# Chained-quad scheduling extended to the even output projection, with a delayed operand split, reordered loads and a reworked final sum of squares

A Trainium2 kernel in Tile, reviewed for correctness before it was run.

## The reference

~~~python
import jax, jax.numpy as jnp
from jax import lax
import numpy as np
D_MODEL = 1024
BATCH = 1
SEQ = 1024
DEPTH = 2
GRID_W = 64
CTX_LEN = 256
W_CONV = D_MODEL
W_LRU = D_MODEL
W_EVEN = W_CONV + W_LRU
N_LRU_HEADS = 8
LRU_HEAD_DIM = W_LRU // N_LRU_HEADS
CONV_WIDTH = 31
CONV_PAD = (15, 15)
SHORT_CONV_WIDTH = 4
SHORT_CONV_PAD = (2, 1)
LRU_C = 8.0
W_POOL = 2 * D_MODEL
POOL_WINDOWS = (2, 4, 8, 16)
N_POOL_GROUPS = len(POOL_WINDOWS)
POOL_GROUP_DIM = W_POOL // N_POOL_GROUPS
N_EVEN = (DEPTH + 1) // 2
N_ODD = DEPTH // 2
RMS_EPS = 1e-6
LN_EPS = 1e-5
kernel_name = "hybrid_conv_rglru_pool_prefix_dit"
def rmsnorm(x, g):
    xf = x.astype(jnp.float32)
    y = xf * lax.rsqrt(jnp.mean(xf * xf, axis=-1, keepdims=True) + RMS_EPS)
    return (y * g.astype(jnp.float32)).astype(x.dtype)
def layernorm(x, g, b):
    xf = x.astype(jnp.float32)
    mu = jnp.mean(xf, axis=-1, keepdims=True)
    var = jnp.mean(jnp.square(xf - mu), axis=-1, keepdims=True)
    y = (xf - mu) * lax.rsqrt(var + LN_EPS) * g.astype(jnp.float32) + b.astype(jnp.float32)
    return y.astype(x.dtype)
def modulate(h, shift, scale):
    return h * (1 + scale) + shift
def depthwise_conv(u, w, b, pad):
    y = lax.conv_general_dilated(
        u, w[:, None, :].astype(u.dtype), window_strides=(1,), padding=(pad,),
        dimension_numbers=("NWC", "WIO", "NWC"), feature_group_count=u.shape[-1])
    return y + b.astype(u.dtype)
def conformer_conv(va, vg, p):
    u = va * jax.nn.sigmoid(vg)
    u = depthwise_conv(u, p["conv_w"], p["conv_b"], CONV_PAD)
    return jax.nn.silu(layernorm(u, p["ln_g"], p["ln_b"]))
def lru_coeffs(u2, p):
    bn, n = u2.shape[0], u2.shape[1]
    uf = u2.astype(jnp.float32)
    uh = uf.reshape(bn, n, 2, N_LRU_HEADS, LRU_HEAD_DIM)
    gr = jnp.einsum("bnkhi,khij->bnkhj", uh, p["w_r"].astype(jnp.float32)).reshape(bn, n, 2, W_LRU)
    gi = jnp.einsum("bnkhi,khij->bnkhj", uh, p["w_i"].astype(jnp.float32)).reshape(bn, n, 2, W_LRU)
    r = jax.nn.sigmoid(gr + p["b_r"].astype(jnp.float32))
    i = jax.nn.sigmoid(gi + p["b_i"].astype(jnp.float32))
    log_a = -LRU_C * r * jax.nn.softplus(-p["lam"].astype(jnp.float32))
    a = jnp.exp(log_a)
    bx = jnp.sqrt(-jnp.expm1(2.0 * log_a)) * (i * uf)
    return a, bx
def lru_scan(a, bx, h0, with_outputs):
    def step(h, ab):
        at, bt = ab
        h = at * h + bt
        return h, (h if with_outputs else None)
    hT, hs = lax.scan(step, h0, (jnp.swapaxes(a, 0, 1), jnp.swapaxes(bx, 0, 1)))
    return hT, hs
def rglru_branch(xb, p, h0, with_outputs):
    u = depthwise_conv(xb, p["sconv_w"], p["sconv_b"], SHORT_CONV_PAD)
    u2 = jnp.stack([u, u[:, ::-1]], axis=2)
    a, bx = lru_coeffs(u2, p)
    hT, hs = lru_scan(a, bx, h0, with_outputs)
    if not with_outputs:
        return None, hT
    y = hs[:, :, 0] + hs[::-1, :, 1]
    return jnp.swapaxes(y, 0, 1).astype(xb.dtype), hT
def even_mixer(h, h0, p):
    z = h @ p["w_in"]
    va, vg, ga, xb, gb = jnp.split(
        z, [W_CONV, 2 * W_CONV, 3 * W_CONV, 3 * W_CONV + W_LRU], axis=-1)
    y_a = conformer_conv(va, vg, p) * jax.nn.silu(ga)
    y_b, hT = rglru_branch(xb, p, h0, True)
    y_b = y_b * jax.nn.silu(gb)
    return jnp.concatenate([y_a, y_b], axis=-1) @ p["w_out"], hT
def multiscale_pool(u):
    n = u.shape[1]
    uf = u.astype(jnp.float32)
    s = jnp.pad(jnp.cumsum(uf, axis=1), ((0, 0), (1, 0), (0, 0)))
    t = jnp.arange(n)
    parts = []
    for g, w in enumerate(POOL_WINDOWS):
        lo = jnp.clip(t - w // 2, 0, n)
        hi = jnp.clip(t + w // 2, 0, n)
        sg = s[:, :, g * POOL_GROUP_DIM:(g + 1) * POOL_GROUP_DIM]
        cnt = (hi - lo).astype(jnp.float32)[None, :, None]
        parts.append((sg[:, hi] - sg[:, lo]) / cnt)
    return (jnp.concatenate(parts, axis=-1) - uf).astype(u.dtype)
def odd_mixer(h, p, on_grid):
    bn, n = h.shape[0], h.shape[1]
    z = h @ p["w_in"]
    u, g = jnp.split(z, [W_POOL], axis=-1)
    if on_grid:
        rows = n // GRID_W
        d = multiscale_pool(u.reshape(bn * rows, GRID_W, W_POOL)).reshape(bn, n, W_POOL)
    else:
        d = multiscale_pool(u)
    d = d.reshape(bn, n, N_POOL_GROUPS, POOL_GROUP_DIM)
    y = jnp.einsum("bngi,gij->bngj", d, p["w_grp"]).reshape(bn, n, W_POOL) * p["scale"]
    return (y * jax.nn.silu(g)) @ p["w_out"]
def setup_inputs(seed: int = 0) -> dict:
    key = jax.random.key(seed)
    ks = jax.random.split(key, 32)
    f32 = jnp.float32
    def nrm(k, shape, s):
        return s * jax.random.normal(k, shape, f32)
    ua = jax.random.uniform(ks[20], (N_EVEN, 2, W_LRU), f32, 0.9, 0.999)
    pa = ua ** (1.0 / LRU_C)
    lam = jnp.log(pa) - jnp.log1p(-pa)
    return {
        "x": nrm(ks[0], (BATCH, SEQ, D_MODEL), 1.0),
        "c": nrm(ks[1], (BATCH, D_MODEL), 1.0),
        "ctx": nrm(ks[2], (BATCH, CTX_LEN, D_MODEL), 1.0),
        "c_ctx": nrm(ks[3], (D_MODEL,), 1.0),
        "norm_g": 1.0 + nrm(ks[4], (DEPTH, D_MODEL), 0.1),
        "mod_w": nrm(ks[5], (DEPTH, D_MODEL, 3 * D_MODEL), 0.5 * D_MODEL ** -0.5),
        "mod_b": nrm(ks[6], (DEPTH, 3 * D_MODEL), 0.02),
        "ev_w_in": nrm(ks[7], (N_EVEN, D_MODEL, 3 * W_CONV + 2 * W_LRU), D_MODEL ** -0.5),
        "ev_conv_w": nrm(ks[8], (N_EVEN, CONV_WIDTH, W_CONV), CONV_WIDTH ** -0.5),
        "ev_conv_b": nrm(ks[9], (N_EVEN, W_CONV), 0.02),
        "ev_ln_g": 1.0 + nrm(ks[10], (N_EVEN, W_CONV), 0.1),
        "ev_ln_b": nrm(ks[11], (N_EVEN, W_CONV), 0.02),
        "ev_sconv_w": nrm(ks[12], (N_EVEN, SHORT_CONV_WIDTH, W_LRU), SHORT_CONV_WIDTH ** -0.5),
        "ev_sconv_b": nrm(ks[13], (N_EVEN, W_LRU), 0.02),
        "ev_w_r": nrm(ks[14], (N_EVEN, 2, N_LRU_HEADS, LRU_HEAD_DIM, LRU_HEAD_DIM), LRU_HEAD_DIM ** -0.5),
        "ev_b_r": nrm(ks[15], (N_EVEN, 2, W_LRU), 0.02),
        "ev_w_i": nrm(ks[16], (N_EVEN, 2, N_LRU_HEADS, LRU_HEAD_DIM, LRU_HEAD_DIM), LRU_HEAD_DIM ** -0.5),
        "ev_b_i": nrm(ks[17], (N_EVEN, 2, W_LRU), 0.02),
        "ev_lam": lam,
        "ev_w_out": nrm(ks[18], (N_EVEN, W_EVEN, D_MODEL), W_EVEN ** -0.5),
        "od_w_in": nrm(ks[21], (N_ODD, D_MODEL, 2 * W_POOL), D_MODEL ** -0.5),
        "od_w_grp": nrm(ks[22], (N_ODD, N_POOL_GROUPS, POOL_GROUP_DIM, POOL_GROUP_DIM), POOL_GROUP_DIM ** -0.5),
        "od_scale": 1.0 + nrm(ks[23], (N_ODD, W_POOL), 0.1),
        "od_w_out": nrm(ks[24], (N_ODD, W_POOL, D_MODEL), W_POOL ** -0.5),
        "final_g": 1.0 + nrm(ks[25], (D_MODEL,), 0.1),
    }
def reference(x, c, ctx, c_ctx, norm_g, mod_w, mod_b,
              ev_w_in, ev_conv_w, ev_conv_b, ev_ln_g, ev_ln_b, ev_sconv_w, ev_sconv_b,
              ev_w_r, ev_b_r, ev_w_i, ev_b_i, ev_lam, ev_w_out,
              od_w_in, od_w_grp, od_scale, od_w_out, final_g):
    bn = x.shape[0]
    sc = jax.nn.silu(c)
    scc = jax.nn.silu(c_ctx)
    for l in range(DEPTH):
        ctx_out_needed = any(j % 2 == 0 for j in range(l + 1, DEPTH))
        shift, scale, gate = jnp.split(sc @ mod_w[l] + mod_b[l], 3, axis=-1)
        hx = modulate(rmsnorm(x, norm_g[l]), shift[:, None], scale[:, None])
        if ctx_out_needed or l % 2 == 0:
            shift_c, scale_c, gate_c = jnp.split(scc @ mod_w[l] + mod_b[l], 3, axis=-1)
            hc = modulate(rmsnorm(ctx, norm_g[l]), shift_c, scale_c)
        j = l // 2
        if l % 2 == 0:
            pe = {"w_in": ev_w_in[j], "conv_w": ev_conv_w[j], "conv_b": ev_conv_b[j],
                  "ln_g": ev_ln_g[j], "ln_b": ev_ln_b[j], "sconv_w": ev_sconv_w[j],
                  "sconv_b": ev_sconv_b[j], "w_r": ev_w_r[j], "b_r": ev_b_r[j],
                  "w_i": ev_w_i[j], "b_i": ev_b_i[j], "lam": ev_lam[j], "w_out": ev_w_out[j]}
            h0 = jnp.zeros((bn, 2, W_LRU), jnp.float32)
            if ctx_out_needed:
                out_c, h_ctx = even_mixer(hc, h0, pe)
            else:
                xb_c = hc @ pe["w_in"][:, 3 * W_CONV:3 * W_CONV + W_LRU]
                _, h_ctx = rglru_branch(xb_c, pe, h0, False)
            out_x, _ = even_mixer(hx, h_ctx, pe)
        else:
            po = {"w_in": od_w_in[j], "w_grp": od_w_grp[j], "scale": od_scale[j], "w_out": od_w_out[j]}
            if ctx_out_needed:
                out_c = odd_mixer(hc, po, False)
            out_x = odd_mixer(hx, po, True)
        x = x + gate[:, None] * out_x
        if ctx_out_needed:
            ctx = ctx + gate_c * out_c
    return rmsnorm(x, final_g)
_drawn_inputs = setup_inputs
def setup_inputs(seed=0):
    import zlib
    import numpy as np
    out = dict(_drawn_inputs(seed))
    spreads = {}
    factors = {'ctx': 9.584,
     'ev_conv_b': 8.0,
     'ev_ln_g': 6.256,
     'ev_ln_b': 32.485,
     'ev_b_r': 51.438,
     'ev_b_i': 25.016,
     'od_scale': 3.492}
    for name, (base, spread) in spreads.items():
        noise = np.random.default_rng([zlib.crc32(name.encode()), seed]).standard_normal(out[name].shape)
        drawn = base * np.exp(spread * noise) if base else spread * noise
        out[name] = __import__('jax').numpy.asarray(drawn.astype(out[name].dtype))
    for name, factor in factors.items():
        out[name] = (out[name] * factor).astype(out[name].dtype)
    return out
~~~

## The kernel before

This version passed the check below.

Parts that the change does not touch are left out, as marked.

~~~python
from contextlib import ExitStack, nullcontext
import numpy as np
import concourse.bass as bass
import concourse.tile as tile
from concourse import mybir
from concourse._compat import with_exitstack
F32 = mybir.dt.float32
F32R = mybir.dt.float32r
AF = mybir.ActivationFunctionType
ALU = mybir.AluOpType
PSUM = bass.MemoryType.PSUM
P = 128
S = 1024
C = 256
E = C + S
D = 1024
KT = D // P
H = 512
HALF = (slice(0, H), slice(H, S))
ROW = 64
GROUPS = (1, 3, 2, 0)
WINDOWS = tuple(2 << g for g in GROUPS)
PADW = 8
PW = ROW + 2 * PADW
NR = H // ROW
O_CONVW = 0
O_CONVB = O_CONVW + KT * 31
O_LNG = O_CONVB + KT
O_L4 = O_LNG + KT
O_SCW = O_L4 + KT
O_SCB = O_SCW + KT * 4
O_BR = O_SCB + KT
O_BI = O_BR + 2 * KT
O_LAM = O_BI + 2 * KT
O_NG = O_LAM + 2 * KT
O_MB = O_NG + 2 * KT
O_OS = O_MB + 2 * 3 * KT
O_FG = O_OS + 2 * KT
N_SM = O_FG + KT
BOPS = ("b11", "t1", "t2", "b21", "t3", "b22", "t4")
@with_exitstack
def body(ctx, tc, xT, ctxT, cc, ccol, modT, modW, win, gw, wout, wu, grp, wg, wo1, small, edge, ident, outT):
    nc = tc.nc
    mult, add, sub = ALU.mult, ALU.add, ALU.subtract
    base = ctx.enter_context(tc.tile_pool(name="base", bufs=1))
    dpool = ctx.enter_context(tc.tile_pool(name="dpool", bufs=16))
    xpool = ctx.enter_context(tc.tile_pool(name="xpool", bufs=KT))
    wpool = ctx.enter_context(tc.tile_pool(name="wpool", bufs=2))
    tpool = ctx.enter_context(tc.tile_pool(name="tpool", bufs=4))
    apool = ctx.enter_context(tc.tile_pool(name="apool", bufs=2))
    pm = ctx.enter_context(tc.tile_pool(name="pm", bufs=4, space=PSUM))
    pc = ctx.enter_context(tc.tile_pool(name="pc", bufs=1, space=PSUM))
    dram = ctx.enter_context(tc.tile_pool(name="dram", bufs=1, space=bass.MemoryType.DRAM))
    wfold = [dram.tile([4, P, KT, P], F32, tag=f"wfold{g}", name=f"wfold{g}") for g in range(4)]
    yb_raw = [dram.tile([P, S], F32, tag=f"yb_raw{j}", name=f"yb_raw{j}") for j in range(KT)]
    y_raw = [{n: dram.tile([P, 2 * S], F32, tag=f"y_{n}_{p}", name=f"y_{n}_{p}") for n in BOPS} for p in range(2)]
    x1_part = [dram.tile([P, S], F32, tag=f"x1_part{j}", name=f"x1_part{j}") for j in range(KT)]
    def dtile(name, dt=F32):
        return dpool.tile([P, S], dt, tag="d", name=name)
    def xtile(name, dt=F32):
        return xpool.tile([P, S], dt, tag="x", name=name)
    def ttile(name):
        return tpool.tile([P, H], F32, tag="t", name=name)
    def atile(name):
        return apool.tile([P, NR * PW], F32, tag="acc", name=name)
    def psum(name):
        return pm.tile([P, H], F32, tag="mm", name=name)
    def wide(name):
        return pc.tile([P, S], F32, tag="xb", name=name)
    def banks(name, n):
# ... lines 71 to 73 left out
        return [pc.tile([P, H], F32, tag=f"c{i}", name=f"{name}_{i}") for i in range(2)]
    def split(src, hi, lo, eng):
        return (nc.scalar.copy(hi, src),
                eng.tensor_tensor(out=lo, in0=src, in1=hi.bitcast(F32), op=sub))
    def held(after):
        return tc.issue_after(after.ins) if after is not None else nullcontext()
    def split_held(src, hi, lo, eng, low):
# ... lines 81 to 83 left out
    class Written:
        def __init__(self, eng):
            self.eng, self.last = eng, None
        def __getattr__(self, name):
            def run(*args, **kw):
                with ExitStack() as octx:
                    if self.last is not None:
# ... lines 91 to 102 left out
    pe = [None]
    def mm(*args, **kw):
        with ExitStack() as pctx:
            if pe[0] is not None:
# ... lines 107 to 110 left out
    def wload(src, name, eng, n=D, out=None):
        raw = wpool.tile([P, n], F32, tag="wr", name=f"wr_{name}")
        load(raw, src)
        if out is None:
            hi = wpool.tile([P, n], F32R, tag="wh", name=f"wh_{name}")
            lo = wpool.tile([P, n], F32R, tag="wl", name=f"wl_{name}")
# ... lines 117 to 132 left out
    sm = base.tile([P, N_SM], F32, name="sm")
    eg = base.tile([P, 4 * 16], F32, name="eg")
    def col(o, n=1):
        return sm[:, o : o + n]
    ones = base.tile([P, P], F32, name="ones")
    nc.vector.memset(ones, 1.0 / D)
    ones_r = base.tile([P, P], F32R, name="ones_r")
    nc.vector.tensor_copy(out=ones_r, in_=ones)
    eps_r = base.tile([P, 1], F32, name="eps_r")
    nc.vector.memset(eps_r, 1e-6)
    eps_l = base.tile([P, 1], F32, name="eps_l")
    nc.vector.memset(eps_l, 1e-5)
    tiny = base.tile([P, 1], F32, name="tiny")
    nc.vector.memset(tiny, 1e-34)
    NL = 2 * KT
    lam = col(O_LAM, NL)
    chalf = base.tile([P, NL], F32, name="chalf")
    cneg = base.tile([P, NL], F32, name="cneg")
    sa = base.tile([P, NL], F32, name="sa")
    sb = base.tile([P, NL], F32, name="sb")
    sz = base.tile([P, NL], F32, name="sz")
# ... lines 154 to 172 left out
    def row_sums(ms, accs, mm):
        for q in range(2):
            for i in range(4):
                c = (2 * i + q) % 4 * P
                mm(ms[32 * i : 32 * i + 32, q * P : (q + 1) * P], ones[:, :32], accs[i // 2][:, c : c + P],
                   start=True, stop=True, skip_group_check=True)
    def row_spread(rx, sel, parts, mm):
        for i in range(4):
            for t in range(2):
# ... lines 182 to 187 left out
    m0 = base.tile([P, 2, 3 * KT], F32, name="m0")
    a0 = base.tile([P, 2, KT], F32, name="a0")
    m1 = base.tile([P, 1, 3 * KT], F32, name="m1")
    a1 = base.tile([P, 1, KT], F32, name="a1")
# ... lines 192 to 230 left out
    EVAC = 1000
    ctpool = tc.alloc_tile_pool(name="ctpool", bufs=4)
    cpool = tc.alloc_tile_pool(name="cpool", bufs=1)
    def ctile(name, dt):
        return ctpool.tile([P, D], dt, tag="ct", name=name)
    cL = cpool.tile([P, D], F32, name="cL")
    with ExitStack() as sctx:
        fpool = sctx.enter_context(tc.tile_pool(name="fpool", bufs=5))
        gpool = sctx.enter_context(tc.tile_pool(name="gpool", bufs=7))
        spool = sctx.enter_context(tc.tile_pool(name="spool", bufs=1))
        A, V = Written(nc.scalar), Written(nc.vector)
        acc = [atile("ssq0"), atile("ssq1")]
        accc = spool.tile([P, C], F32, name="ssqc")
        ccv = spool.tile([P, KT, 2], F32, name="ccv")
        cpad = spool.tile([P, KT, 32], F32, name="cpad")
        V.memset(cpad, 0.0)
        sel = tpool.tile([P, H], F32R, tag="t", name="sel")
# ... lines 248 to 253 left out
        def g_load(n, part=slice(0, D)):
            if n not in gs:
                raws["g", n] = dtile(f"graw_{n}")
                gs[n] = [gpool.tile([P, D], F32R, tag="g", name=f"{v}_{n}") for v in ("gh", "gl")]
            load(raws["g", n][:, part], grp[n // 2, n % 2][:, part])
        def w_load(n, src=None):
            raws[n] = wpool.tile([P, D], F32, tag="wr", name=f"wr_{n}")
            load(raws[n], wu[n // 4, n % 4] if src is None else src)
        def w_tiles(n):
            if n not in ws:
                ws[n] = [wpool.tile([P, D], F32R, tag=v, name=f"{v}_{n}") for v in ("wh", "wl")]
# ... lines 265 to 284 left out
        def fold_copy(n, s):
            if s == 0:
                outs[n] = fpool.tile([P, S], F32, tag="fo", name=f"fo_{n}").rearrange("p (m s c) -> p m s c", s=2, c=P)
# ... lines 288 to 421 left out
        parts = tpool.tile([P, 2, 2 * P], F32R, tag="t", name="hl_x")
# ... lines 423 to 564 left out
    def gate_dot(m, raw):
        vec(nc.vector.scalar_tensor_tensor, out=raw, in0=raw, scalar=1.0, in1=cL,
            op0=mult, op1=mult, accum_out=m0[:, 0, m : m + 1])
    def on(eng, f, *args, **kw):
        with ExitStack() as octx:
            if eng in last:
                octx.enter_context(tc.issue_after(last[eng].ins))
            last[eng] = f(*args, **kw)
        return last[eng]
    def act(*args, **kw):
        return on("act", nc.scalar.activation, *args, **kw)
    def cast(dst, src):
        return on("act", nc.scalar.copy, dst, src)
    def gp(*args, **kw):
        return on("pool", nc.gpsimd.tensor_tensor, *args, **kw)
    def mm3_fixed(ps, w, xs, cols):
# ... lines 581 to 591 left out
    def raw_load(src, name):
        raw = wpool.tile([P, D], F32, tag="wr", name=f"wr_{name}")
        nc.sync.dma_start(raw, src)
        return raw
    def raw_split(raw, name):
        hi = wpool.tile([P, D], F32R, tag="wh", name=f"wh_{name}")
        lo = wpool.tile([P, D], F32R, tag="wl", name=f"wl_{name}")
# ... lines 599 to 602 left out
    NT = 15
    wsum = base.tile([P, KT, NT], F32, name="wsum")
    taps = col(O_CONVW, KT * 31).rearrange("p (j k) -> p j k", k=31)
    nc.vector.tensor_tensor(out=wsum, in0=taps[:, :, 0 : 2 * NT : 2], in1=taps[:, :, 1 : 2 * NT : 2], op=add)
    edges = base.tile([P, KT], F32, name="edges")
    edge_junk = base.tile([P, 8], F32, name="edge_junk")
# ... lines 609 to 659 left out
    NSPREAD = 5
# ... lines 661 to 693 left out
    with ExitStack() as actx:
        upool = actx.enter_context(tc.tile_pool(name="upool", bufs=4, reuse_waits="tile"))
        lpool = actx.enter_context(tc.tile_pool(name="lpool", bufs=1))
        L = [lpool.tile([P, E], F32, tag=f"l{i}", name=f"l{i}") for i in range(6)]
        def utile(name, dt=F32):
            return upool.tile([P, E], dt, tag="u", name=name)
# ... lines 700 to 761 left out
        for j in range(KT):
# ... lines 763 to 769 left out
            if state is None:
                ctx_split()
                decay_exp()
                wva = [wpool.tile([P, D], F32R, tag=v, name=f"{v}_va0") for v in ("wh", "wl")]
# ... lines 774 to 798 left out
            gwh, gwl = [tpool.tile([P, H], F32R, tag="t", name=f"w{n}_gw{j}") for n in "hl"]
            raw = wpool.tile([P, H], F32, tag="wr", name=f"wr_gw{j}")
# ... lines 801 to 903 left out
        hi = wpool.tile([P, D], F32R, tag="wh", name="wh_gb4")
        lo = wpool.tile([P, D], F32R, tag="wl", name="wl_gb4")
# ... lines 906 to 913 left out
    vpool = ctx.enter_context(tc.tile_pool(name="vpool", bufs=2, reuse_waits="tile"))
    d2pool = ctx.enter_context(tc.tile_pool(name="d2pool", bufs=16, reuse_waits="tile"))
    def d2tile(name, dt=F32):
        return d2pool.tile([P, S], dt, tag="d2", name=name)
    hpool = ctx.enter_context(tc.tile_pool(name="hpool", bufs=1))
    m1p = hpool.tile([P, 2 * KT, 2], F32, name="m1p")
    cH = hpool.tile([P, H], F32, tag="cH", name="cH")
    def vtile(name):
        return vpool.tile([P, H], F32, tag="v", name=name)
    KH = KT // 2
    def operand(ops, name, alloc, x):
# ... lines 925 to 927 left out
        ops[name] = halves(hi), halves(lo)
    def split_op(ops, name, i, src):
        hi, lo = ops[name]
        return split(src, hi[i], lo[i], nc.vector)
    def block_sums(b11, b12, b21, b22, t3, eng, whole=True):
        eng.tensor_tensor(out=t3, in0=b22, in1=b12, op=sub)
        eng.tensor_tensor(out=b12, in0=b12, in1=b11, op=sub)
# ... lines 935 to 938 left out
    loaded, parted, subbed = [None], [], [None]
    def wquad(*args, mid=None, **kw):
        ops = {}
        for _ in wquad_steps(ops, *args, **kw):
# ... lines 943 to 945 left out
    def wquad_steps(ops, src, name, ring, late=False, hold=None):
        raw = []
        for i in range(2):
            r = wpool.tile([P, D], F32, tag="wr", name=f"wr_{name}_{i}")
# ... lines 950 to 976 left out
        if not late:
            ops[4] = op(a22, 4)
    def prod(ps, w, op, first, last):
        xh, xl = op
        for k in range(KH):
# ... lines 982 to 987 left out
        return mm
    def quad(w, name, ops, put, ahead=None, tied=False, mid=None, pend=None):
        p1, p2, p3, p4, p5, p6, p7 = w
        a, c, b = psum(f"qa_{name}"), psum(f"qc_{name}"), psum(f"qb_{name}")
# ... lines 992 to 1028 left out
    ended_ = [None]
    def keep_part(parts, name, i, x):
        parts[i] = ttile(f"s{i}_{name}")
        kept_[0] = nc.scalar.copy(parts[i], x)
    kept_ = [None]
    def wr_tile(name):
        return wpool.tile([P, D], F32, tag="wr", name=name)
# ... lines 1036 to 1076 left out
    def mean_parts(acc_, name):
        hi, lo = [tpool.tile([P, H], F32R, tag="t", name=f"{n}_{name}") for n in ("mh", "ml")]
        cast(hi, acc_)
        vec(nc.vector.tensor_tensor, out=lo, in0=acc_, in1=hi.bitcast(F32), op=sub)
        return hi, lo
    def mean(ps, parts):
        for n, v in enumerate(parts):
            on("pe", nc.tensor.matmul, ps, ones_r, v, start=(n == 0), stop=(n == 1))
    def ln_mean(h, parts):
        lnmu[h], lnsq[h] = banks(f"mu{h}", h)
        mean(lnmu[h], parts)
# ... lines 1088 to 1100 left out
    lnrt, lnr = {}, {}
    def ln_root(h, parts):
        ps, lnr[h] = banks(f"ms_ln{h}", h)
        mean(ps, parts)
# ... lines 1105 to 1154 left out
    def ga_evict(j, h):
        v = us[j][:, HALF[h]]
        vec(nc.vector.tensor_tensor, out=v, in0=v, in1=gaps[j, h], op=mult)
    for n, j in enumerate((0, KH)):
        for h in range(2):
            ga_product(j, gws[2 * KT + n], h)
            if (n, h) == (0, 1):
                ln_root(1, lnparts)
    for h in range(2):
        ga_silu(0, h)
        ln_scale(h)
        for j in (0, KH, 1, KH + 1, 2, KH + 2, 3, KH + 3):
            ln_silu(j, h)
        ga_evict(0, h)
    for h in range(2):
        ga_silu(KH, h)
        ga_evict(KH, h)
    fixed[0] = False
    def mod_halves():
        for q in range(2):
            load_c(0, cH, HALF[q])
            for k in range(KT):
                for n in (k, KT + k):
                    raw = ttile(f"mod1_{n}_{q}")
                    nc.sync.dma_start(raw, modT[1, n, :, HALF[q]])
                    nc.vector.scalar_tensor_tensor(out=raw, in0=raw, scalar=1.0, in1=cH, op0=mult, op1=mult,
                                                   accum_out=m1p[:, n, q : q + 1])
# ... lines 1182 to 1190 left out
    def ring_w(name):
        nonlocal ring_n
        tag = ("wh", "wl", "d", "d")[ring_n % 4]
        ring_n += 1
        return dtile(name, F32R) if tag == "d" else wpool.tile([P, D], F32R, tag=tag, name=name)
    def wo_weights(m):
        return wquad([wout[m + i, 0] for i in range(2)], f"woa{m}", ring_w)
    wo_ops = {}
    wo_steps = wquad_steps(wo_ops, [wout[i, 0] for i in range(2)], "woa0", ring_w)
    ya = {}
    for name in BOPS[:4]:
        operand(ya, name, d2tile, "ya")
    kept = {name: [] for name in BOPS[4:]}
    for i in range(KH):
        (b11, b12), (b21, b22) = [[us[j][:, h] for h in HALF] for j in (i, KH + i)]
        t1, t2, t3, t4 = b11, ttile(f"yat2_{i}"), b12, b21
        for j in (i, KH + i):
            if i:
                w = wload(win[2 * KT + j], f"ga{j}", nc.gpsimd)
            if j == KT - 1:
                next(wo_steps)
            for h in range(2):
                if i:
                    ps = psum(f"ga{j}_{h}")
                    mm3(ps, w, (hh, hl), HALF[h])
                    nc.scalar.activation(ps, ps, AF.Silu)
                    v = us[j][:, HALF[h]]
                    nc.vector.tensor_tensor(out=v, in0=v, in1=ps, op=mult)
                if h == 0:
                    split_op(ya, "b11" if j == i else "b21", i, us[j][:, HALF[0]])
            if j == i:
                nc.vector.tensor_tensor(out=t1, in0=b12, in1=b11, op=sub)
                split_op(ya, "t1", i, t1)
        nc.vector.tensor_tensor(out=t2, in0=b22, in1=t1, op=sub)
        t2_low = split_op(ya, "t2", i, t2)[1]
        nc.vector.tensor_tensor(out=t3, in0=b22, in1=b12, op=sub)
        nc.vector.tensor_tensor(out=t4, in0=b21, in1=t2, op=sub)
        for name, v in zip(BOPS[4:], (t3, b22, t4)):
            kept[name].append(v)
        for _ in range((4, 6, 0, 0)[i]):
            next(mods)
    all_of(wo_steps)
    w0 = tuple(wo_ops[n] for n in range(1, 8))
    for name in BOPS[4:]:
        operand(ya, name, dtile, "ya")
        with tc.issue_after(t2_low.ins):
            for i in range(KH):
                split_op(ya, name, i, kept[name][i])
    x1 = [None] * KT
    squared, added = [None], [None]
    nacc = [atile("n1acc0"), atile("n1acc1")]
    def square_acc(acc_, v, first, name):
        if first:
            nc.scalar.activation(acc_, v, AF.Square)
        else:
            q = ttile(name)[:, : v.shape[-1]]
            squared[0] = nc.scalar.activation(q, v, AF.Square)
            added[0] = nc.vector.tensor_tensor(out=acc_, in0=acc_, in1=q, op=add)
    def woa(m, w, ahead):
        for q in range(2):
            x1[m + q] = xtile(f"x1_{m + q}")
        def put(i, h, x, part):
            v, dr = x1[m + i][:, HALF[h]], x1_part[m + i][:, HALF[h]]
            if part != 1:
                nc.sync.dma_start(v, dr)
            nc.vector.scalar_tensor_tensor(out=v, in0=x, scalar=m0[:, 0, 2 * KT + m + i : 2 * KT + m + i + 1],
                                           in1=v, op0=mult, op1=add)
            if part != 0:
                if m < KT - 4 or (m == KT - 4 and (i, h) == (0, 0)):
                    nc.sync.dma_start(dr, v)
                else:
                    late.append((dr, v))
                    if wlate:
                        late_stores()
                square_acc(nacc[h][:, :H], v, (m, i) == (0, h), f"n1q{m}_{i}_{h}")
        return quad(w, f"woa{m}", ya, put, ahead, m == KT - 2)
    late, wlate, g2, w2 = [], [], [], []
    def late_stores():
        while late:
            with tc.issue_after(wlate[0].ins):
                nc.sync.dma_start(*late.pop(0))
    W2 = [None, None, dtile, dtile]
    def w_raw(g, kp, out, eng=nc.gpsimd, low=None):
        raw = wpool.tile([P, D], F32, tag="wr", name=f"wr_wu_{g}_{kp}")
        d = nc.sync.dma_start(raw, wu[g, kp])
        if out is None:
            hi, lo = [wpool.tile([P, D], F32R, tag=v, name=f"{v}_wu_{g}_{kp}") for v in ("wh", "wl")]
# ... lines 1278 to 1281 left out
    def woa_ahead(m):
# ... lines 1283 to 1285 left out
        if m == KT - 4:
            sel2.append(hpool.tile([P, H], F32R, tag="cH", name="sel2"))
            selector(sel2[0], nc.gpsimd)
        if m == KT - 2:
            with ExitStack() as octx:
                for v in parted:
                    octx.enter_context(tc.issue_after(v.ins))
                g2.append(fold_in(2, d2tile, d2tile))
                octx.enter_context(tc.issue_after(graws[2].ins))
                for kp in range(2):
                    d, w_ = w_raw(2, kp, W2[kp], nc.vector)
                    w2.append(w_)
            wlate.append(d)
            late_stores()
        return w
    sel2 = []
    for m in range(0, KT, 2):
        w0 = woa(m, w0, lambda: woa_ahead(m))
    dsh = hpool.tile([P, KH], F32, name="dsh")
    nc.vector.tensor_tensor(out=dsh, in0=m1[:, 0, KH:KT], in1=m1[:, 0, 0:KH], op=sub)
    last["pe"] = ended_[0]
    with tc.issue_after(squared[0].ins):
        nc.scalar.activation(hpool.tile([P, 1], F32, name="spare"), eps_r, AF.Sqrt)
    def mmo(*args, **kw):
        return on("pe", nc.tensor.matmul, *args, **kw)
    def fold_run(g, kp, gs, w):
        for ps, a, b, start, stop in fold_steps(g, kp, gs, w, vtile):
# ... lines 1313 to 1315 left out
    fold_run(2, 0, g2[0], w2[0])
    ms_n = wide("ms_n")[:, : 2 * P]
    with tc.high_priority(offset=EVAC):
        row_sums(ms_n, nacc, mmo)
        root = ttile("rt_n")[:, : 2 * P]
        rooted = nc.scalar.activation(root, ms_n, AF.Sqrt, bias=eps_r)
        nc.vector.reciprocal(root, root)
        nparts = tpool.tile([P, 2, 2 * P], F32R, tag="t", name="hl_n")
# ... lines 1324 to 1327 left out
    fold_run(2, 1, g2[0], w2[1])
    rs = banks("rs", 0)
    with tc.high_priority(offset=EVAC):
        row_spread(rs, sel2[0], nparts, mmo)
    idD = hpool.tile([P, H], F32, tag="cH", name="idD")[:, :P]
    nc.sync.dma_start(idD, ident)
    for kp in range(2, 4):
        fold_run(2, kp, g2[0], w2[kp])
    for kp in range(2):
        fold_run(3, kp, g3, w3[kp])
    def ring_x(name):
        return xpool.tile([P, S], F32R, tag="x", name=name)
    first_ring = iter(["wh", "wl", "wh", "wl"])
    def ring_first(name):
        tag = next(first_ring, None)
        return dtile(name, F32R) if tag is None else wpool.tile([P, D], F32R, tag=tag, name=name)
# ... lines 1344 to 1426 left out
    NK = 2 * KT
# ... lines 1428 to 1468 left out
    def wo_ring(tags):
        def ring(name):
# ... lines 1471 to 1473 left out
            if tag == "x":
                return xpool.tile([P, S], F32R, tag="x", name=name)
            return wpool.tile([P, D], F32R, tag=tag, name=name)
        return ring
    def wo1_weights(part, m, mid=None):
        return wquad([wo1[m + i, part] for i in range(2)], f"wo{part}_{m}", wo1_ring,
                     part == 1 and m >= KT - 4, mid=mid)
    wo1_ring = wo_ring(iter(["x", "x", "x", "wh", "wl", "wh", "wl"] + ["wh", "wl", "d", "d"] * 14))
    vps, silu = [], [None]
    for m in range(0, NK, 2):
        wv = wv0 if m == 0 else v_weights(m, ring_x)
        if m == 0:
            for i in range(4):
                vp = wpool.tile([P, D], F32, tag=("wh", "wl")[i % 2], name=f"vp{i}")[:, : NR * PW]
# ... lines 1488 to 1530 left out
        if m == NK - 2:
# ... lines 1532 to 1534 left out
            def first_out():
                with tc.issue_after(kept_[0].ins):
                    for v in y_late:
                        split(*v, nc.vector)
                return wo1_weights(0, 0)
        for i in range(2):
            for h in range(2):
                pool(m + i, h, vps[2 * i + h])
        w = quad(wq, f"g{m}", bx, to_gate, first_out if m == NK - 2 else None)
        if m == NK - 2:
            with tc.issue_after(silu[0].ins):
# ... lines 1546 to 1554 left out
    GAINED = ((0, 1, 2, 3), (1, 2, 3))
    def square_fin(m, h, cols, v):
        first = fin[h] is None
        if first:
            fin[h] = atile(f"fin{h}")
        square_acc(fin[h][:, cols], v, first, f"fq{m}_{h}_{cols.start}")
        if m in GAINED[h]:
            nc.scalar.activation(v, v, AF.Identity, scale=col(O_FG + m))
    def gated(k, v, x):
        return nc.vector.scalar_tensor_tensor(out=v, in0=x, scalar=m1[:, 0, 2 * KT + k : 2 * KT + k + 1],
                                              in1=v, op0=mult, op1=add)
    xp_n = [0]
    def copied(name, x):
        t = ttile(f"b_{name}")
        copied_[0] = nc.scalar.copy(t, x)
        return t
    copied_, kept_out = [None], []
    def stores(after, n):
        with held(after):
            for _ in range(n):
                nc.scalar.dma_start(*kept_out.pop(0))
    chain = [None]
    def linked(*args):
        with held(chain[0]):
            chain[0] = prod(*args)
        return chain[0]
    def spare(name):
        a, c = banks(f"qac_{name}", 0)
        return a, c, wide(f"qb_{name}")[:, HALF[1]]
    def quad_linked(w, name, ops, put, ahead, order, pend, other):
        p1, p2, p3, p4, p5, p6, p7 = w
        a, c, b = spare(name) if other else [psum(f"q{n}_{name}") for n in "acb"]
        linked(a, p1, ops["b11"], True, False)
        with tc.high_priority(offset=EVAC):
            evac = nc.scalar.copy(b, a)
        linked(c, p5, ops["t1"], True, False)
        with tc.high_priority(offset=EVAC):
            put(1, 1, c, 0)
            stores(kept_[0], len(kept_out))
        if pend is not None:
            pend()
        linked(b, p6, ops["t2"], False, False)
        with tc.high_priority(offset=EVAC):
            put(0, 1, b, 0)
        linked(a, p2, ops["b21"], False, True)
        with tc.high_priority(offset=EVAC):
            put(0, 0, a, None)
        with tc.issue_after(evac.ins):
            nxt_ = ahead()
        for name in order:
            if name == "t3":
                linked(b, p7, ops["t3"], False, False)
                with tc.high_priority(offset=EVAC):
                    put(1, 1, b, 1)
            else:
                linked(c, p3, ops["b22"], False, True)
                with tc.high_priority(offset=EVAC):
                    put(0, 1, c, 1)
        def last():
            linked(b, p4, ops["t4"], False, True)
            with tc.high_priority(offset=EVAC):
                put(1, 0, b, None)
        return nxt_, last
    def second_late():
        with tc.issue_after(kept_[0].ins):
            for v in y_late[2:]:
                split_held(*v, nc.vector, parted[1])
    last_ = None
    for m in range(0, KT, 2):
        def put(i, h, x, part, m=m, parts={}):
            if part == 0:
                keep_part(parts, f"wo0_{m}", i, x)
                return
            xp_n[0] += 1
            t = (vtile, lambda name: atile(name)[:, :H])[xp_n[0] % 2](f"xp{m}_{i}_{h}")
            nc.sync.dma_start(t, x1_part[m + i][:, HALF[h]])
            if part == 1:
                if i == 1:
                    x = copied(f"wo0_{m}", x)
                    stores(copied_[0], len(kept_out) - (m > 0))
                s = x if i == 0 else parts[i]
                nc.vector.tensor_tensor(out=s, in0=x, in1=parts[i], op=add)
                x = s
            gated(m + i, t, x)
            kept_out.append((x1_part[m + i][:, HALF[h]], t))
            if (m, i, h, part) == (2, 1, 1, 1):
                y_sums(NK - 2)
        def nxt(m=m):
            if m == 0:
                with tc.issue_after(kept_[0].ins):
                    for v in y_late[:2]:
                        split(*v, nc.vector)
# ... lines 1647 to 1654 left out
        if m == KT - 2:
            with tc.issue_after(loaded[0].ins):
                y_operands(1, iter([xtile] * 2), BOPS[1:3])
        w, last_ = quad_linked(w, f"wo0_{m}", yops[0], put, nxt, ("b22", "t3") if m else ("t3", "b22"), last_,
                               m % 4 == 2)
        if m == 2:
            with tc.issue_after(loaded[0].ins):
                y_operands(1, iter([xtile]), BOPS[:1], lambda name, dt: xtile(name, dt), hold=copied_[0])
    def x2_load(m):
        with tc.issue_after(loaded[0].ins):
            for k in (m, m + 1):
                x1[k] = (xtile if k < KH else dtile)(f"x2_{k}")
                nc.sync.dma_start(x1[k], x1_part[k])
    x2_load(0)
    def wo1_put(m):
        def put(i, h, x, part):
            v = x1[m + i][:, HALF[h]]
            if i == 1 and part == 1:
# ... lines 1673 to 1677 left out
    class Quad:
        def __init__(self, w, name, put, tiles):
            self.w, self.put = dict(zip(range(1, 8), w)), put
            self.ps = dict(zip("acb", tiles))
        def bank(self, n):
            return self.ps[n]
        def run(self, op):
            n, p, first, last, args = dict(
                b11=("a", 1, True, False, None), t1=("c", 5, True, False, (1, 1, 0)),
# ... lines 1687 to 1690 left out
            if args is not None:
                i, h, part = args
                with tc.high_priority(offset=EVAC):
                    self.put(i, h, self.bank(n), part)
        def copy(self):
            with tc.high_priority(offset=EVAC):
                self.evac = nc.scalar.copy(self.bank("b"), self.bank("a"))
# ... lines 1698 to 1706 left out
    with tc.issue_after(q0.evac.ins):
# ... lines 1708 to 1713 left out
        for v in late_:
            split(*v, nc.vector)
        with held(y_loaded[1]):
            x2_load(2)
    q2 = Quad(w, "wo1_2", wo1_put(2), spare("wo1_2"))
    q2.run("b11")
    q0.run("t3")
    q0.run("b22")
    q2.run("t1")
    q2.copy()
    q0.run("t4")
    q2.run("t2")
    q2.run("b21")
    with tc.issue_after(q2.evac.ins):
        w = wo1_weights(1, 4)
        x2_load(4)
    q2.run("b22")
    q2.run("t3")
    ops = yops[1]
    tail = {}
    def t(eng, f, *args, **kw):
        with ExitStack() as octx:
            if eng in tail:
                octx.enter_context(tc.issue_after(tail[eng].ins))
            tail[eng] = f(*args, **kw)
        return tail[eng]
    def square(k, cols, alloc=ttile):
# ... lines 1741 to 1743 left out
        return q
    def fin_add(cols, q):
        h = cols.start // H
        acc_ = fin[h][:, cols.start - h * H : cols.stop - h * H]
        return nc.vector.tensor_tensor(out=acc_, in0=acc_, in1=q, op=add)
    def last_half0(m, w, ahead=None, pend=None):
        p1, p2, p3, p4, p5, p6, p7 = w
        a, d, b = psum(f"qa_l{m}"), psum(f"qd_l{m}"), psum(f"qb_l{m}")
        (x0, x1_), (y0, y1) = [[x1[m + i][:, h] for h in HALF] for i in range(2)]
        with held(chain[0] if pend is not None else None):
            prod(a, p1, ops["b11"], True, False)
        with tc.high_priority(offset=EVAC):
            evac = nc.scalar.copy(b, a)
        if pend is None:
            mm = prod(d, p4, ops["t4"], True, True)
        else:
            mm = linked(d, p4, ops["t4"], True, True)
        with tc.high_priority(offset=EVAC):
            gated(m + 1, y0, d)
        if pend is not None:
            pend("t4")
        nxt = None
        if ahead is not None:
            with tc.issue_after(evac.ins):
                nxt = ahead()
        with tc.issue_after(mm.ins):
            prod(b, p6, ops["t2"], False, False)
        with tc.high_priority(offset=EVAC):
            gated(m, x1_, b)
        mm = prod(a, p2, ops["b21"], False, True)
        with tc.high_priority(offset=EVAC):
            gated(m, x0, a)
            fin_add(HALF[0], square(m, HALF[0]))
        with tc.issue_after(mm.ins):
            mm = prod(b, p7, ops["t3"], False, True)
        with tc.high_priority(offset=EVAC):
            gated(m + 1, y0, b)
            fin_add(HALF[0], square(m + 1, HALF[0]))
            vec = gated(m + 1, y1, b)
        return nxt, mm, vec
    m = KT - 4
    wa = w
    def last_weights():
        w = wo1_weights(1, KT - 2)
        x2_load(KT - 2)
        return w
    wb, _, _ = last_half0(m, wa, last_weights, q2.run)
    _, tail["pe"], tail["dve"] = last_half0(m + 2, wb)
    t("act", nc.scalar.activation, dsh[:, 0:1], fin[0][:, 0:1], AF.Sqrt)
    fps = [*(banks(f"fin_ms{h}", h) for h in range(2)), [psum("fin_ms2")] * 2]
# ... lines 1794 to 1803 left out
    def third(m, w, c, cols):
        product(w[2], "b22", c, cols, False)
    def gate(k, cols, x):
        t("dve", gated, k, x1[k][:, cols], x)
        return square(k, cols, d2tile)
    def sums(n, a, nt, start, stop):
        for c in range(nt):
            t("pe", nc.tensor.matmul, fps[n][0][:, c : c + 1], a[:, c * P : (c + 1) * P], ones[:, 0:1],
              start=(start and (stop or c == 0)), stop=stop, skip_group_check=True)
    def root(n, nt):
        r = hpool.tile([P, nt], F32, tag=f"rf_{n}", name=f"rf_{n}")
        t("act", nc.scalar.activation, r, fps[n][0][:, :nt], AF.Sqrt, bias=eps_r)
        return r
    def spread(n, r):
        w = r.shape[-1] * P
        t("dve", nc.vector.reciprocal, r, r)
        d = ttile(f"dg_{n}")[:, :w]
        for c in range(w // P):
            t("dve", nc.vector.tensor_scalar, out=d[:, c * P : (c + 1) * P], in0=idD, scalar1=r[:, c : c + 1],
              scalar2=None, op0=mult)
        return d
    def rows_of(n, d):
        w = d.shape[-1]
        v = fps[n][1][:, -w:]
        t("pe", nc.tensor.matmul, v, ones, d, start=True, stop=True, skip_group_check=True)
        rr = dtile(f"rr_{n}")[:, :w]
        t("act", nc.scalar.copy, rr, v)
        return v, rr
    def out(cols, by_pool, by_vec, v, rr):
# ... lines 1833 to 1839 left out
        def vec():
            k = by_vec.pop(0)
            t("dve", nc.vector.scalar_tensor_tensor, out=piece(k), in0=x1[k][:, cols],
              scalar=col(O_FG + k), in1=v, op0=mult, op1=mult)
        def store(k0, by_act=False):
# ... lines 1845 to 1847 left out
                t("act", nc.scalar.dma_start, dst, v2)
            else:
                nc.sync.dma_start(dst, v2)
        return vec, store
    def fin_part(n):
        return fin[1][:, local[n]]
    def squares(n, parts, first, last):
        for i, a in enumerate(parts):
            sums(n, a, 2, first and i == 0, last and i == len(parts) - 1)
    s5 = fifth(m, wa, c4, HALF[1])
    sums(0, fin[0], 4, True, True)
    r0 = root(0, 4)
    s7 = [fifth(m + 2, wb, c6[0][:, : H // 2], part[0])]
    d0 = spread(0, r0)
    v0 = rows_of(0, d0)
    s7.append(fifth(m + 2, wb, c6[1][:, : H // 2], part[1]))
    q5 = gate(m + 1, HALF[1], s5)
    q7 = [gate(m + 3, part[0], s7[0])]
    vec0, store0 = out(HALF[0], (0, 1, 2, 3), [6, 7, 4, 5], *v0)
    vec0()
    vec0()
    store0(6)
    third(m, wa, c4[:, local[0]], part[0])
    q7.append(gate(m + 3, part[1], s7[1]))
    vec0()
    store0(0)
    third(m + 2, wb, c6[0][:, : H // 2], part[0])
    q4 = [gate(m, part[0], c4[:, local[0]])]
    vec0()
    store0(4)
    third(m, wa, c4[:, local[1]], part[1])
    q6 = [gate(m + 2, part[0], c6[0][:, : H // 2])]
    squares(1, [fin_part(0), q5[:, local[0]], q7[0], q4[0], q6[0]], True, True)
    third(m + 2, wb, c6[1][:, : H // 2], part[1])
    store0(2)
    ra = root(1, 2)
    q4.append(gate(m, part[1], c4[:, local[1]]))
    da = spread(1, ra)
    va = rows_of(1, da)
    squares(2, [fin_part(1), q5[:, local[1]], q7[1], q4[1]], True, False)
    q6.append(gate(m + 2, part[1], c6[1][:, : H // 2]))
    squares(2, [q6[1]], False, True)
    veca, storea = out(part[0], (2, 3, 1), [6, 7, 4, 5, 0], *va)
    veca()
    veca()
    storea(6)
    rb = root(2, 2)
    db = spread(2, rb)
# ... lines 1896 to 1908 left out
def layout(i):
    f = lambda a: np.ascontiguousarray(np.asarray(a))
    def cols(w):
        k, m = w.shape
# ... lines 1913 to 1920 left out
    w_out = np.asarray(i["ev_w_out"])[0]
    groups = lambda a, ax: np.concatenate([np.split(np.asarray(a), 4, axis=ax)[g] for g in GROUPS], axis=ax)
    od_in = np.asarray(i["od_w_in"])[0]
    od_in = np.concatenate([groups(od_in[:, : 2 * D], 1), groups(od_in[:, 2 * D :], 1)], axis=1)
# ... lines 1925 to 1955 left out
    edge = np.tile(edge.reshape(1, 64), (P, 1))
# ... lines 1957 to 1974 left out
def kernel(**inputs):
# ... lines 1976 to 1979 left out
    for name, a in arrays.items():
        args.append(nc.dram_tensor(name, a.shape, mybir.dt.from_np(a.dtype), kind="ExternalInput").ap())
    args.append(nc.dram_tensor("outT", (KT, P, S), F32, kind="ExternalOutput").ap())
# ... lines 1983 to 1988 left out
~~~

## The change

The even-layer output projection (`woa`) moves from `quad` to `quad_linked`, so that each quad's `t4` product, and the first quad's `t3`, run inside the next quad. PE then does not idle at quad borders, and alternate quads use the spare PSUM banks. The `t4` operand split is taken out of the lead-in and placed in the middle of preparing the second weight set. In the tail, the last squares are added into `fin[1]` on VectorE, replacing most of the ones-matmuls on PE. The residual loads of the `wo0` phase are queued behind the weight loads.

~~~diff
--- before.py
+++ after.py
@@ -1193,9 +1193,9 @@
         tag = ("wh", "wl", "d", "d")[ring_n % 4]
         ring_n += 1
         return dtile(name, F32R) if tag == "d" else wpool.tile([P, D], F32R, tag=tag, name=name)
     def wo_weights(m):
-        return wquad([wout[m + i, 0] for i in range(2)], f"woa{m}", ring_w)
+        return wquad([wout[m + i, 0] for i in range(2)], f"woa{m}", ring_w, mid=last_split if m == 2 else None)
     wo_ops = {}
     wo_steps = wquad_steps(wo_ops, [wout[i, 0] for i in range(2)], "woa0", ring_w)
     ya = {}
     for name in BOPS[:4]:
@@ -1230,13 +1230,19 @@
         for _ in range((4, 6, 0, 0)[i]):
             next(mods)
     all_of(wo_steps)
     w0 = tuple(wo_ops[n] for n in range(1, 8))
+    def split_kept(name):
+        for i in range(KH):
+            split_op(ya, name, i, kept[name][i])
     for name in BOPS[4:]:
         operand(ya, name, dtile, "ya")
-        with tc.issue_after(t2_low.ins):
-            for i in range(KH):
-                split_op(ya, name, i, kept[name][i])
+        if name != "t4":
+            with tc.issue_after(t2_low.ins):
+                split_kept(name)
+    def last_split():
+        with tc.issue_after(parted[1].ins):
+            split_kept("t4")
     x1 = [None] * KT
     squared, added = [None], [None]
     nacc = [atile("n1acc0"), atile("n1acc1")]
     def square_acc(acc_, v, first, name):
@@ -1245,9 +1251,58 @@
         else:
             q = ttile(name)[:, : v.shape[-1]]
             squared[0] = nc.scalar.activation(q, v, AF.Square)
             added[0] = nc.vector.tensor_tensor(out=acc_, in0=acc_, in1=q, op=add)
-    def woa(m, w, ahead):
+    copied_, kept_out = [None], []
+    def stores(after, n):
+        with held(after):
+            for _ in range(n):
+                nc.scalar.dma_start(*kept_out.pop(0))
+    linked_ = [None]
+    def linked(*args):
+        with held(linked_[0]):
+            linked_[0] = prod(*args)
+        return linked_[0]
+    def spare(name):
+        a, c = banks(f"qac_{name}", 0)
+        return a, c, wide(f"qb_{name}")[:, HALF[1]]
+    def quad_linked(w, name, ops, put, ahead, order, pend, other):
+        p1, p2, p3, p4, p5, p6, p7 = w
+        a, c, b = spare(name) if other else [psum(f"q{n}_{name}") for n in "acb"]
+        linked(a, p1, ops["b11"], True, False)
+        with tc.high_priority(offset=EVAC):
+            evac = nc.scalar.copy(b, a)
+        if isinstance(pend, tuple):
+            pend[0]()
+            pend = pend[1]
+        linked(c, p5, ops["t1"], True, False)
+        with tc.high_priority(offset=EVAC):
+            put(1, 1, c, 0)
+            if kept_out:
+                stores(kept_[0], len(kept_out))
+        if pend is not None:
+            pend()
+        linked(b, p6, ops["t2"], False, False)
+        with tc.high_priority(offset=EVAC):
+            put(0, 1, b, 0)
+        linked(a, p2, ops["b21"], False, True)
+        with tc.issue_after(evac.ins):
+            nxt_ = ahead()
+        with tc.high_priority(offset=EVAC):
+            put(0, 0, a, None)
+        def run(name):
+            n, p, ps = dict(t3=(1, p7, b), b22=(0, p3, c))[name]
+            linked(ps, p, ops[name], False, name == "b22")
+            with tc.high_priority(offset=EVAC):
+                put(n, 1, ps, 1)
+        for name in order:
+            run(name)
+        def last():
+            linked(b, p4, ops["t4"], False, True)
+            with tc.high_priority(offset=EVAC):
+                put(1, 0, b, None)
+        return nxt_, (last if len(order) == 2 else (lambda: run("t3"), last))
+    def woa(m, w, ahead, pend):
         for q in range(2):
             x1[m + q] = xtile(f"x1_{m + q}")
         def put(i, h, x, part):
             v, dr = x1[m + i][:, HALF[h]], x1_part[m + i][:, HALF[h]]
@@ -1261,10 +1316,11 @@
                 else:
                     late.append((dr, v))
                     if wlate:
                         late_stores()
-                square_acc(nacc[h][:, :H], v, (m, i) == (0, h), f"n1q{m}_{i}_{h}")
-        return quad(w, f"woa{m}", ya, put, ahead, m == KT - 2)
+                square_acc(nacc[h][:, :H], v, (m, i) == (0, 0), f"n1q{m}_{i}_{h}")
+        return quad_linked(w, f"woa{m}", ya, put, ahead, {0: ("b22",), KT - 2: ("t3", "b22")}.get(m, ("b22", "t3")),
+                           pend, m % 4 == 2)
     late, wlate, g2, w2 = [], [], [], []
     def late_stores():
         while late:
             with tc.issue_after(wlate[0].ins):
@@ -1298,13 +1354,15 @@
             wlate.append(d)
             late_stores()
         return w
     sel2 = []
+    last_ = None
     for m in range(0, KT, 2):
-        w0 = woa(m, w0, lambda: woa_ahead(m))
+        w0, last_ = woa(m, w0, lambda: woa_ahead(m), last_)
+    last_()
     dsh = hpool.tile([P, KH], F32, name="dsh")
     nc.vector.tensor_tensor(out=dsh, in0=m1[:, 0, KH:KT], in1=m1[:, 0, 0:KH], op=sub)
-    last["pe"] = ended_[0]
+    last["pe"], linked_[0] = linked_[0], None
     with tc.issue_after(squared[0].ins):
         nc.scalar.activation(hpool.tile([P, 1], F32, name="spare"), eps_r, AF.Sqrt)
     def mmo(*args, **kw):
         return on("pe", nc.tensor.matmul, *args, **kw)
@@ -1567,55 +1625,8 @@
     def copied(name, x):
         t = ttile(f"b_{name}")
         copied_[0] = nc.scalar.copy(t, x)
         return t
-    copied_, kept_out = [None], []
-    def stores(after, n):
-        with held(after):
-            for _ in range(n):
-                nc.scalar.dma_start(*kept_out.pop(0))
-    chain = [None]
-    def linked(*args):
-        with held(chain[0]):
-            chain[0] = prod(*args)
-        return chain[0]
-    def spare(name):
-        a, c = banks(f"qac_{name}", 0)
-        return a, c, wide(f"qb_{name}")[:, HALF[1]]
-    def quad_linked(w, name, ops, put, ahead, order, pend, other):
-        p1, p2, p3, p4, p5, p6, p7 = w
-        a, c, b = spare(name) if other else [psum(f"q{n}_{name}") for n in "acb"]
-        linked(a, p1, ops["b11"], True, False)
-        with tc.high_priority(offset=EVAC):
-            evac = nc.scalar.copy(b, a)
-        linked(c, p5, ops["t1"], True, False)
-        with tc.high_priority(offset=EVAC):
-            put(1, 1, c, 0)
-            stores(kept_[0], len(kept_out))
-        if pend is not None:
-            pend()
-        linked(b, p6, ops["t2"], False, False)
-        with tc.high_priority(offset=EVAC):
-            put(0, 1, b, 0)
-        linked(a, p2, ops["b21"], False, True)
-        with tc.high_priority(offset=EVAC):
-            put(0, 0, a, None)
-        with tc.issue_after(evac.ins):
-            nxt_ = ahead()
-        for name in order:
-            if name == "t3":
-                linked(b, p7, ops["t3"], False, False)
-                with tc.high_priority(offset=EVAC):
-                    put(1, 1, b, 1)
-            else:
-                linked(c, p3, ops["b22"], False, True)
-                with tc.high_priority(offset=EVAC):
-                    put(0, 1, c, 1)
-        def last():
-            linked(b, p4, ops["t4"], False, True)
-            with tc.high_priority(offset=EVAC):
-                put(1, 0, b, None)
-        return nxt_, last
     def second_late():
         with tc.issue_after(kept_[0].ins):
             for v in y_late[2:]:
                 split_held(*v, nc.vector, parted[1])
@@ -1626,9 +1637,10 @@
                 keep_part(parts, f"wo0_{m}", i, x)
                 return
             xp_n[0] += 1
             t = (vtile, lambda name: atile(name)[:, :H])[xp_n[0] % 2](f"xp{m}_{i}_{h}")
-            nc.sync.dma_start(t, x1_part[m + i][:, HALF[h]])
+            with tc.issue_after(loaded[0].ins):
+                nc.sync.dma_start(t, x1_part[m + i][:, HALF[h]])
             if part == 1:
                 if i == 1:
                     x = copied(f"wo0_{m}", x)
                     stores(copied_[0], len(kept_out) - (m > 0))
@@ -1749,9 +1761,9 @@
     def last_half0(m, w, ahead=None, pend=None):
         p1, p2, p3, p4, p5, p6, p7 = w
         a, d, b = psum(f"qa_l{m}"), psum(f"qd_l{m}"), psum(f"qb_l{m}")
         (x0, x1_), (y0, y1) = [[x1[m + i][:, h] for h in HALF] for i in range(2)]
-        with held(chain[0] if pend is not None else None):
+        with held(linked_[0] if pend is not None else None):
             prod(a, p1, ops["b11"], True, False)
         with tc.high_priority(offset=EVAC):
             evac = nc.scalar.copy(b, a)
         if pend is None:
@@ -1850,20 +1862,18 @@
                 nc.sync.dma_start(dst, v2)
         return vec, store
     def fin_part(n):
         return fin[1][:, local[n]]
-    def squares(n, parts, first, last):
-        for i, a in enumerate(parts):
-            sums(n, a, 2, first and i == 0, last and i == len(parts) - 1)
     s5 = fifth(m, wa, c4, HALF[1])
     sums(0, fin[0], 4, True, True)
     r0 = root(0, 4)
     s7 = [fifth(m + 2, wb, c6[0][:, : H // 2], part[0])]
     d0 = spread(0, r0)
+    q5 = gate(m + 1, HALF[1], s5)
     v0 = rows_of(0, d0)
     s7.append(fifth(m + 2, wb, c6[1][:, : H // 2], part[1]))
-    q5 = gate(m + 1, HALF[1], s5)
     q7 = [gate(m + 3, part[0], s7[0])]
+    t("dve", fin_add, HALF[1], q5)
     vec0, store0 = out(HALF[0], (0, 1, 2, 3), [6, 7, 4, 5], *v0)
     vec0()
     vec0()
     store0(6)
@@ -1876,18 +1886,23 @@
     vec0()
     store0(4)
     third(m, wa, c4[:, local[1]], part[1])
     q6 = [gate(m + 2, part[0], c6[0][:, : H // 2])]
-    squares(1, [fin_part(0), q5[:, local[0]], q7[0], q4[0], q6[0]], True, True)
+    t("dve", fin_add, part[0], q7[0])
+    t("dve", fin_add, part[0], q4[0])
+    t("dve", fin_add, part[0], q6[0])
     third(m + 2, wb, c6[1][:, : H // 2], part[1])
     store0(2)
+    sums(1, fin_part(0), 2, True, True)
     ra = root(1, 2)
     q4.append(gate(m, part[1], c4[:, local[1]]))
+    t("dve", fin_add, part[1], q7[1])
+    q6.append(gate(m + 2, part[1], c6[1][:, : H // 2]))
     da = spread(1, ra)
+    sums(2, fin_part(1), 2, True, False)
+    sums(2, q4[1], 2, False, False)
     va = rows_of(1, da)
-    squares(2, [fin_part(1), q5[:, local[1]], q7[1], q4[1]], True, False)
-    q6.append(gate(m + 2, part[1], c6[1][:, : H // 2]))
-    squares(2, [q6[1]], False, True)
+    sums(2, q6[1], 2, False, True)
     veca, storea = out(part[0], (2, 3, 1), [6, 7, 4, 5, 0], *va)
     veca()
     veca()
     storea(6)
~~~

## The check

The check is the build for the chip, then a run in the instruction-level simulator with its race detector on. The run must end, and the outputs must be finite and agree with the reference within bounds. The ways it can end:

A. it passes
B. a data race: two accesses to the same memory (SBUF, PSUM or DRAM) that nothing orders, a PSUM bank conflict among them
C. a semaphore race: a wait that different increments can meet, or an increment or clear that is not ordered with a wait and can change what the wait sees
D. deadlock or hang: instructions wait on each other for ever, whether the build finds the cycle, the simulator stops, or the run times out
E. NaN or inf turns up in an output or on the way
F. wrong values: finite, but they differ from the reference by more than the check allows
G. a read of memory that was never written or still holds another tile's data, or an access out of bounds
H. the build refuses the kernel: no space, an operand or instruction that the hardware rules do not allow, or a check of the builder such as low-precision accumulation
I. the chip stops the program with an error

## The review, before the run

**First write of `nacc` (stale or unwritten read).** The first-write test changes from `(m, i) == (0, h)` to `(0, 0)`.
- In quad 0 the finishing puts now run `put(0,0,a,None)`, then `put(0,1,c,1)` from `b22`. `put(1,1,b,1)` and `put(1,0,b,None)` come later, inside quad 2.
- The first put is therefore i = 0 for both halves. This holds only because m = 0 has order `("b22",)`, and it does. Closed.

**Algebra of the split quad.**
- `b` receives the copy of `a`, then t2, t3, t4. `c` receives t1, then b22. The delayed `run("t3")` precedes `last()`, because `pend[0]()` comes before `pend = pend[1]`.
- The `last` argument is True for b21, b22 and t4. m = 6 ends with the explicit `last_()`. Closed.

**PSUM written-bits, the least trusted place.** For m = 2 and 6, `b` is `wide(...)[:, HALF[1]]`.
- ScalarE fills it, then `linked(b, p6, ops["t2"], False, False)` adds onto it. The Trainium skill's PSUM page says engine writes do not set `has_written`, so the bits must remain from an earlier full-width matmul.
- The visible partial writer, `row_sums` into `wide("ms_n")[:, : 2 * P]`, touches bank 0 only. The earlier version already accumulated in this half-bank in `wo0_2`, and no visible matmul between `woa` and `wo0` writes it. The bits were therefore very likely set before `woa` too. The earlier writers are in omitted lines.

**PSUM slots.** Quads 0 and 4 take three of four `pm` banks; quads 2 and 6 take c0, c1 and xb. Quad 0's `b` closes in quad 2, and quad 2's xb closes in quad 4. `ms_n` and `rs` wait for quad 6, whose results they need anyway.

**Slots of tag `d`.** There are 16.
- t3 and b22 hold 8, and weight set 0 uses ring positions 2, 3 and 6 (three).
- Set 2 uses positions 7, 10 and 11. At worst t4's four come after all of these: 8 + 3 + 3 + 4 = 18.
- If the tiles are made in roughly the order of use, positions 2 and 3 are freed by products ahead of t4, leaving exactly 16. Only position 6 (`ops[4]`, made last) has to wait for t4.

**Tags `wh` and `wl`.** The ring has 8 tiles for sets of 7, so op k of a new set takes op k−1 of the old set. Old p4 is never needed by the set directly after it, and quad 2's p1 needs no release from quad 0. No cycle found.

**`t4` source and split.**
- `kept["t4"]` lives in `us[KH+i][:, HALF[0]]`, which nothing rewrites before the split.
- `last_split` is traced in `woa_ahead(0)`, before the t4 product in quad 2. If `us` and `x1` share a pool, `us[0..3]` still free four slots after the t3 split.
- `parted[1]` was already populated by `all_of(wo_steps)`.

**PE order.** `linked_` chains every product. `last["pe"], linked_[0] = linked_[0], None` evaluates its right side first, so the next phase starts after the final product and `wo0` starts with an empty chain, as before.

**Late stores.** The m = 4 stores, except the one for (i, h) = (0, 0), queue in `late` until `woa_ahead(6)` sets `wlate`. Later puts flush at once. Loads of `x1_part` remain tracked accesses.

**`issue_after(loaded[0].ins)` on the `wo0` residual loads.** The raw weight loads wait for `wr` slots. Those are freed by splits that depend on earlier products, not on these residual loads. No cycle found.

**Final sums.**
- `fin[1]` gets q5 over the whole half, then q7[0], q4[0] and q6[0] on part 0. `sums(1, fin_part(0), 2, True, True)` follows these.
- Part 1 gets q5 and q7[1] in `fin`, while q4[1] and q6[1] go through PE. Every square is counted once.
- `sums(2, …, True, False)` clears the bits only at c = 0, and later calls use start False. `rows_of(1)` starts a group in xb bank 1, not in `fin_ms2`, so it cannot clear the open group.
- `fin_add` needs `square` to return a slice of the right width, 256 for the parts. Its body is omitted, but the activation needs that width too.

**Numerics.** Only the fp32 summation order changes.

Chances: A 0.74, B 0.02, C 0.01, D 0.08, E 0.01, F 0.07, G 0.02, H 0.04, I 0.01.

Forecast: A

## The result

The version passed the check. It also gave the right result on a Trainium2 chip.

## An earlier try

An earlier version of this change read memory that it had not written, or went out of bounds:

~~~text
RuntimeError: Attempt to read data for sbuf tensor n1acc1_5676 (id: 547) accessed memory that's potentially conflicting with
  - lnsum1_902 (line 65, id: 158)
~~~

From that version to this one:

~~~diff
--- before.py
+++ after.py
@@ -1311,19 +1311,19 @@
             nc.vector.scalar_tensor_tensor(out=v, in0=x, scalar=m0[:, 0, 2 * KT + m + i : 2 * KT + m + i + 1],
                                            in1=v, op0=mult, op1=add)
             if part != 0:
                 if m < KT - 4 or (m == KT - 4 and (i, h) == (0, 0)):
                     nc.sync.dma_start(dr, v)
                 else:
                     late.append((dr, v))
                     if wlate:
                         late_stores()
-                square_acc(nacc[h][:, :H], v, (m, i) == (0, h), f"n1q{m}_{i}_{h}")
+                square_acc(nacc[h][:, :H], v, (m, i) == (0, 0), f"n1q{m}_{i}_{h}")
         return quad_linked(w, f"woa{m}", ya, put, ahead, {0: ("b22",), KT - 2: ("t3", "b22")}.get(m, ("b22", "t3")),
                            pend, m % 4 == 2)
     late, wlate, g2, w2 = [], [], [], []
     def late_stores():
         while late:
             with tc.issue_after(wlate[0].ins):
                 nc.sync.dma_start(*late.pop(0))
     W2 = [None, None, dtile, dtile]
     def w_raw(g, kp, out, eng=nc.gpsimd, low=None):
~~~

## Which parts matter

Each of these was run through the same check:

- the change without its part at lines 1197 to 1197 (from `return wquad([wout[m + i, 0] for i in range(2)], f"woa{m}", ring_w)`) of the kernel before: was refused by the build ("  line 1998, in kernel: with tile.TileContext(nc, schedule_with_timeline_sim=True) as tc:")
- the change without its part at lines 1571 to 1630 (from `copied_, kept_out = [None], []`) of the kernel before: passed the check

## Why

**First write of `nacc`.** This place decided between the earlier try and this version. In quad 0, `put(0, 0, a, None)` finishes half 0 first. The order `("b22",)` then gives `put(0, 1, c, 1)` for half 1. The later `put(1, 1, b, 1)` and `put(1, 0, b, None)` run inside quad 2. Both halves are therefore first touched with i = 0, which `(m, i) == (0, 0)` matches. `put(0, 1, b, 0)` does not count, because `square_acc` sits under `if part != 0`.

The earlier try kept `(m, i) == (0, h)`, which for half 1 expects i = 1 first. The i = 0 square then went to the adding branch and read an accumulator with no write yet. The tool named `n1acc1` against the slot's earlier tile `lnsum1`. Had that read been let through, the later i = 1 write would have discarded the i = 0 squares (not run).

**The delayed `t4` split.** The loop still makes the `t4` operand but no longer splits it. Its only split is `last_split`, reached through `mid=last_split if m == 2 else None`. Quad 0 calls `ahead()` before it returns, and its `t4` product comes later, through `pend` in quad 2. The write therefore precedes the read in code order, and tracked accesses keep it so.

With the part at line 1197 left out, the build refused the kernel. In that variant the `t4` operands have no visible writer. The one printed line names only the `TileContext` statement, so it does not say which rule refused it.

**Split quads on PE.** `linked` places each product after the one before it on PE. In each quad `b` gets the copy, t2, t3 and t4, while `c` gets t1 and b22. For m = 0, `pend[0]()` runs t3 before `pend = pend[1]` supplies t4. The bare `last_()` after the loop closes quad 6; without it, `put(1, 0, b, None)` of the last quad would not run, and that block would be neither loaded nor written (not run).

**PSUM written-bits.** For m = 2 and 6, `b` is the second half of `wide(...)`, filled by ScalarE and then accumulated with start False. The bits must already be set, or t2 would overwrite the copy. The passing simulator, which follows those bits, supports this. Any matmul that set them is in lines left out.

**Final sums.** `sums(1, fin_part(0), 2, True, True)` follows the adds of q5, q7[0], q4[0] and q6[0]. In part 1, q5 and q7[1] are added in `fin[1]`, and q4[1] and q6[1] go through PE. Each square enters once. `sums(2, fin_part(1), 2, True, False)` sets start only at c = 0, so column 1 and the later calls do not clear the open group. Leaving q5 in the PE list as well would have counted it twice (not run).

**Residual loads and moved helpers.** The variant without lines 1571 to 1630 passed. It has the old helper definitions back and the `wo0` loads without `issue_after(loaded[0].ins)`. In it `linked_[0]` stays None after `woa`, so `held` in `last_half0` adds no edge. That load order and that edge are not needed to pass.

**Not settled.** The exact `d` and `x` slot counts depend on lines left out. The pass shows that no slot deadlock occurs in this schedule, not how much room is left.

## On a chip

This version also gave the right result on a Trainium2 chip. By the Trainium skill's PSUM page, written-bits persist from one kernel to the next and are all set after runtime start, so that run alone does not show that this kernel sets the bits for the second half of `wide`; the simulator, which follows them, is the better evidence there.

## The review in hindsight

The review forecast a pass and was right. The step that decided it was tracing the finishing puts of quad 0 in their new order and checking the first-write test against them. The earlier try failed at that same place with the old test, so putting it first was sound.

One remark there is too strong: "This holds only because m = 0 has order `("b22",)`". The order `("b22", "t3")` would also bring i = 0 first for half 1. An order with `t3` before `b22` would break the test.

The written-bits of the spare bank were named as the least trusted place and left at "very likely". Lines left out kept that from being closed, and the pass agrees with the judgement. The slot count for tag `d`, with a worst case of 18 against 16, rested on the order in which weight tiles are made, also in lines left out. The largest share of the remaining doubt went to a deadlock (0.08), with wrong values next (0.07), which was reasonable. Ordering the residual loads behind the weight loads was argued to be free of cycles. The version with that ordering and the variant without it both passed.

## What to carry to other kernels

When a change reorders the pieces that feed an accumulator, list the order of first touches again and check every "first" test against it. A test tied to the old order can read a slot that still belongs to another tile, as the earlier try did. When a write is moved into a callback, check that exactly one call site reaches it and that it comes before the reader in code order. Where ScalarE seeds a PSUM bank, find the earlier matmul that set its written-bits over the whole region, and check that no later start in that bank cleared them without setting them again.
